# A change to a kernel

A Trainium2 kernel in Tile for eight cores. Each change is traced through the code before it is run; then its result is given, and at the end why.

## The inputs

From the reference program:

~~~python
D_MODEL = 2048
BATCH = 1
SEQ = 256
DEPTH = 1
N_META = 16
BLOCK = 128
PAD = BLOCK - N_META
ATT_WIDTH = D_MODEL // 2
ATT_HEAD_DIM = 64
ATT_Q_HEADS = ATT_WIDTH // ATT_HEAD_DIM
ATT_KV_HEADS = 2
ATT_GROUP = ATT_Q_HEADS // ATT_KV_HEADS
ATT_KV_WIDTH = ATT_KV_HEADS * ATT_HEAD_DIM
WINDOW = 128
ROPE_THETA = 10000.0
RET_WIDTH = D_MODEL - ATT_WIDTH
RET_HEAD_DIM = 256
RET_HEADS = RET_WIDTH // RET_HEAD_DIM
MIX_WIDTH = ATT_WIDTH + RET_WIDTH
SPLITS = [ATT_WIDTH,
          ATT_WIDTH + ATT_KV_WIDTH,
          ATT_WIDTH + 2 * ATT_KV_WIDTH,
          ATT_WIDTH + 2 * ATT_KV_WIDTH + RET_WIDTH,
          ATT_WIDTH + 2 * ATT_KV_WIDTH + 2 * RET_WIDTH,
          ATT_WIDTH + 2 * ATT_KV_WIDTH + 3 * RET_WIDTH]
IN_COLS = ATT_WIDTH + 2 * ATT_KV_WIDTH + 4 * RET_WIDTH
PEER_HEADS = 8
PEER_N_KEYS = 128
PEER_N_EXPERTS = PEER_N_KEYS * PEER_N_KEYS
PEER_D_KEY = 256
PEER_HALF = PEER_D_KEY // 2
PEER_TOPK = 16
PEER_TOKEN_BLOCK = 128
LN_EPS = 1e-5
def setup_float32(seed: int = 0) -> dict:
    key = jax.random.key(0)
    ks = jax.random.split(key, 16)
    nrm = lambda k, shape: jax.random.normal(k, shape, jnp.float32)
    x = nrm(ks[0], (BATCH, SEQ, D_MODEL))
    meta_tokens = nrm(ks[1], (N_META, D_MODEL))
    ln_in_g = 1.0 + 0.02 * nrm(ks[2], (D_MODEL,))
    ln_in_b = 0.02 * nrm(ks[3], (D_MODEL,))
    beta = DEEPNORM_BETA
    col_scale = jnp.concatenate([
        jnp.ones((ATT_WIDTH + ATT_KV_WIDTH,), jnp.float32),
        jnp.full((ATT_KV_WIDTH,), beta, jnp.float32),
        jnp.ones((2 * RET_WIDTH,), jnp.float32),
        jnp.full((RET_WIDTH,), beta, jnp.float32),
        jnp.ones((RET_WIDTH,), jnp.float32)])
    w_in = nrm(ks[4], (DEPTH, D_MODEL, IN_COLS)) * (D_MODEL ** -0.5) * col_scale
    att_sinks = 0.5 * nrm(ks[5], (DEPTH, ATT_Q_HEADS))
    w_out = nrm(ks[6], (DEPTH, MIX_WIDTH, D_MODEL)) * (MIX_WIDTH ** -0.5) * beta
    ln_mix_g = 1.0 + 0.02 * nrm(ks[7], (DEPTH, D_MODEL))
    ln_mix_b = 0.02 * nrm(ks[8], (DEPTH, D_MODEL))
    peer_wq = nrm(ks[9], (DEPTH, D_MODEL, PEER_HEADS * PEER_D_KEY)) * (D_MODEL ** -0.5)
    peer_subkeys = nrm(ks[10], (DEPTH, PEER_HEADS, 2, PEER_N_KEYS, PEER_HALF)) * (PEER_HALF ** -0.5)
    peer_u = nrm(ks[11], (DEPTH, PEER_N_EXPERTS, D_MODEL)) * (D_MODEL ** -0.5)
    peer_v = nrm(ks[12], (DEPTH, PEER_N_EXPERTS, D_MODEL)) * beta
    ln_ffn_g = 1.0 + 0.02 * nrm(ks[13], (DEPTH, D_MODEL))
    ln_ffn_b = 0.02 * nrm(ks[14], (DEPTH, D_MODEL))
    return {"x": x, "meta_tokens": meta_tokens, "ln_in_g": ln_in_g, "ln_in_b": ln_in_b,
            "w_in": w_in, "att_sinks": att_sinks, "w_out": w_out,
            "ln_mix_g": ln_mix_g, "ln_mix_b": ln_mix_b,
            "peer_wq": peer_wq, "peer_subkeys": peer_subkeys, "peer_u": peer_u, "peer_v": peer_v,
            "ln_ffn_g": ln_ffn_g, "ln_ffn_b": ln_ffn_b}
def setup_float32(seed=0):
    import zlib
    import numpy as np
    out = dict(_drawn_inputs(seed))
    spreads = {}
    factors = {'att_sinks': 8.0, 'ln_ffn_g': 2.779, 'ln_ffn_b': 2.788}
    for name, (base, spread) in spreads.items():
        noise = np.random.default_rng([zlib.crc32(name.encode()), seed]).standard_normal(out[name].shape)
        drawn = base * np.exp(spread * noise) if base else spread * noise
        out[name] = __import__('jax').numpy.asarray(drawn.astype(out[name].dtype))
    for name, factor in factors.items():
        out[name] = (out[name] * factor).astype(out[name].dtype)
    return out
def setup_inputs():
    return {k: jnp.asarray(v).astype(jnp.bfloat16) for k, v in setup_float32(0).items()}
~~~

## The kernel

This version passes the check below. Parts that the changes do not touch are left out, as marked.

~~~python
import ml_dtypes
import numpy as np
import concourse.bass as bass
import concourse.tile as tile
from concourse import mybir
BF = mybir.dt.bfloat16
F32 = mybir.dt.float32
U32 = mybir.dt.uint32
A = mybir.AluOpType
AF = mybir.ActivationFunctionType
AX = mybir.AxisListType
GROUPS = [list(range(8))]
# ... lines 13 to 23 left out
def _tables():
# ... lines 25 to 56 left out
    cb = np.concatenate([eighth, sel.reshape(128, 1024)], 1).astype(bf)
# ... lines 58 to 61 left out
    aa = angles(64, np.arange(128) % 32)
    ar = angles(256, np.arange(128))
    cf = np.concatenate([np.cos(aa), np.sin(aa), np.cos(ar), np.sin(ar)], 1).astype(np.float32)
    dec = np.zeros((4, 128, 640), np.float32)
    for h in range(4):
        g = 1.0 - 2.0 ** (-5.0 - h)
        for col, (k0, kn, q0, qn) in zip((0, 256, 512), ((0, 16, 16, 256), (16, 128, 16, 256), (144, 128, 144, 128))):
            rel = (q0 + np.arange(qn))[None, :] - (k0 + np.arange(kn))[:, None]
# ... lines 70 to 75 left out
    return ident.astype(bf), blk, ca, cb, cf, dec, pc
def kernel(tc, ins, outs):
    nc = tc.nc
    id_np, blk_np, ca_np, cb_np, cf_np, dec_np, pc_np = _tables()
# ... lines 80 to 82 left out
    cb_d = nc.inline_tensor(cb_np, name="cbf")
# ... lines 84 to 91 left out
    dma = nc.sync.dma_start
    def vec(k):
        return ins[k][0] if len(ins[k].shape) == 2 else ins[k][:]
    p0_cm = tc.sbuf_pool(name="p0", bufs=1)
    p0 = p0_cm.__enter__()
# ... lines 97 to 101 left out
    pmm = mm_cm.__enter__()
    putr_cm = tc.psum_pool(name="putr", bufs=2)
    putr = putr_cm.__enter__()
    early_cm = tc.sbuf_pool(name="early", bufs=1)
    early = early_cm.__enter__()
    def mm(shape, dtype=F32):
        return pmm.tile(shape, dtype, name="mm", tag="mm")
    def tr(shape, dtype=BF):
        return ptr.tile(shape, dtype, name="tr", tag="tr")
    def wide(name, tag):
        return p0.tile([128, 2048], BF, name=name, tag=tag)
    pid = nc.sync.partition_id()
    hd, kv = pid // 2, pid // 4
    wr = w_in.rearrange("(c p) n -> p c n", p=128)
    E = mybir.EngineType
    order = tc.manual_schedule(engines={E.SP, E.PE, E.DVE, E.Activation, E.Pool})
    order.__enter__()
    xt = [wide(f"x{k}", f"recv{k}") for k in range(2)]
    xm = early.tile([128, 256], BF, name="xm")
    for h in range(2):
        dma(out=xt[0][:, 1024 * h:1024 * h + 1024], in_=x[0:128, 1024 * h:1024 * h + 1024])
    adma = nc.scalar.dma_start
    warm = p0.tile([128, 1], F32, name="warm")
    nc.vector.memset(warm[:], 0.0)
    nc.scalar.activation(warm[:], warm[:], AF.Exp)
    dma(out=xm[:], in_=ins["meta_tokens"].rearrange("t (q f) -> (t q) f", q=8))
    ident_t = p0.tile([128, 128], BF, name="ident")
    adma(out=ident_t[:], in_=id_d[:, :])
    gbrow = p0.tile([16, 2, 128], BF, name="gbrow")
    adma(out=gbrow[:, 0, :], in_=ins["ln_in_g"].rearrange("(c p) -> c p", p=128))
# ... lines 132 to 137 stand in the diff
    for n, k in enumerate(("ln_in_g", "ln_in_b", "ln_mix_g", "ln_mix_b", "ln_ffn_g", "ln_ffn_b")):
        adma(out=gv[:, n, :], in_=vec(k).rearrange("(q f) -> q f", q=8))
# ... lines 140 to 148 stand in the diff
    wkv = early.tile([128, 16, 128], BF, name="wkv")
    waq = early.tile([128, 16, 128], BF, name="waq")
    wrk = p0.tile([128, 16, 256], BF, name="wrk", tag="big0")
    wrq = p0.tile([128, 16, 256], BF, name="wrq", tag="big1")
    wnat = early.tile([128, 16, 384], BF, name="wnat")
    dma(out=wkv[:, :, 0:64], in_=wr[:, :, bass.ds(kv * 64 + 1024, 64)])
    dma(out=wkv[:, :, 64:128], in_=wr[:, :, bass.ds(kv * 64 + 1152, 64)])
    dma(out=waq[:], in_=wr[:, :, bass.ds(pid * 128, 128)])
    ca = early.tile([128, ca_np.shape[1]], BF, name="ca")
    dma(out=ca[:], in_=ca_d[:, :])
    cf = early.tile([128, cf_np.shape[1]], F32, name="cf")
    dma(out=cf[:, 0:544], in_=cf_d[:, 0:544])
    dma(out=wrk[:], in_=wr[:, :, bass.ds(hd * 256 + 2304, 256)])
    dma(out=cf[:, 544:1088], in_=cf_d[:, 544:1088])
    dma(out=wrq[:], in_=wr[:, :, bass.ds(hd * 256 + 1280, 256)])
    dec = early.tile([128, 640], F32, name="dec")
    dma(out=dec[:], in_=dec_d[bass.ds(hd, 1), :, :].rearrange("a p f -> (a p) f"))
    pc = p0.tile([128, 4], F32, name="pc")
    dma(out=pc[:], in_=pc_d[bass.ds(pid, 1), :, :].rearrange("a p f -> (a p) f"))
# ... lines 168 to 185 stand in the diff
    sel = cb[:, 128:1152].rearrange("p (a b) -> p a b", a=8)
    cosa, sina, cosr, sinr = (cf[:, 272 * k:272 * k + 272] for k in range(4))
    neghalf = p0.tile([128, 1], F32, name="neghalf")
    nc.vector.memset(neghalf[:], -0.5)
    ebase = p0.tile([128, 16], F32, name="ebase")
    nc.vector.memset(ebase[:], float(np.exp(np.float64(1.0))))
    def rsqrt_eps(var_ap, name):
        ve = p0.tile([128, 1], F32, name=f"ve_{name}")
        nc.vector.tensor_scalar(ve[:], var_ap, EPS, None, A.add)
        rs = p0.tile([128, 1], F32, name=f"rs_{name}")
        nc.gpsimd.tensor_tensor(rs[:], ve[:], neghalf[:], A.pow)
        return rs
    gbc = p0.tile([128, 2, 16], F32, name="gbc")
    hT = early.tile([128, 16, 272], BF, name="hT")
    class Norm:
        def __init__(self, t, name):
            self.t, self.name = t, name
            self.st = early.tile([128, 4, 6], F32, name=f"st_{name}")
            self.mv = early.tile([128, 2], F32, name=f"mv_{name}")
        def stats(self, ks):
            for k in ks:
                nc.vector.bn_stats(self.st[:, k, :], self.t[:, 512 * k:512 * k + 512])
# ... lines 208 to 210 left out
        def apply(self):
            nc.vector.tensor_scalar(self.t[:], self.t[:], self.mv[:, 0:1], self.rs[:], A.subtract, A.mult)
    class Own:
        def __init__(self, src, name):
            self.src, self.name = src, name
        def local(self):
            st = p0.tile([128, 6], F32, name=f"ost_{self.name}")
            mv = p0.tile([128, 2], F32, name=f"omv_{self.name}")
            nc.vector.bn_stats(st[:], self.src)
            nc.vector.bn_aggr(mv[:], st[:])
            nc.vector.scalar_tensor_tensor(mv[:, 1:2], mv[:, 0:1], mv[:, 0:1], mv[:, 1:2], A.mult, A.add)
            self.mv = mv
        def combine(self):
            self.ps = tr([128, 2], F32)
            nc.tensor.matmul(self.ps[:], lhsT=blkf[:], rhs=self.mv[:], start=True, stop=True)
        def rstd(self):
            m2 = p0.tile([128, 4], F32, name=f"om2_{self.name}")
            nc.vector.tensor_copy(m2[:, 0:2], self.ps[:])
            nc.vector.scalar_tensor_tensor(m2[:, 2:3], m2[:, 0:1], m2[:, 0:1], m2[:, 1:2], A.mult, A.subtract)
            nc.vector.tensor_scalar(m2[:, 3:4], m2[:, 2:3], -1.0, EPS, A.mult, A.add)
            rs = p0.tile([128, 1], F32, name=f"ors_{self.name}")
            nc.gpsimd.tensor_tensor(rs[:], m2[:, 3:4], neghalf[:], A.pow)
            self.mean, self.rs = m2[:, 0:1], rs
        def centre(self, tmp, n):
            nc.vector.scalar_tensor_tensor(tmp, self.src, self.mean, gb[:, n, :], A.subtract, A.mult)
        def scale(self, tmp, dst, n):
            nc.vector.scalar_tensor_tensor(dst, tmp, self.rs[:], gb[:, n + 1, :], A.mult, A.add)
    uT = []
    evac = [0]
    def transpose_u(engines):
        m = len(uT)
        ut = p0.tile([128, 16, 128], BF, name="ut", tag=f"ut{m}")
        uT.append(ut)
        for b in range(2):
            ps = putr.tile([128, 8, 128], BF, name="ups")
            for c in range(8):
                s = 1024 * b + 128 * c
                nc.tensor.transpose(ps[:, c, :], un[m][:, s:s + 128], ident)
            if engines[b] == "v":
                nc.vector.tensor_copy(ut[:, 8 * b:8 * b + 8, :], ps[:])
            else:
                nc.scalar.copy(ut[:, 8 * b:8 * b + 8, :], ps[:])
        load_u()
    def evac_h(dst, ps, c, eng):
        if eng == "a":
            nc.scalar.activation(dst, ps, AF.Identity, bias=gbc[:, 1, c:c + 1], scale=gbc[:, 0, c:c + 1])
        else:
            nc.vector.tensor_scalar(dst, ps, gbc[:, 0, c:c + 1], gbc[:, 1, c:c + 1], A.mult, A.add)
# ... lines 259 to 262 left out
    rk = early.tile([128, 2, 272], BF, name="rk")
    rq = early.tile([128, 2, 256], BF, name="rq")
    av = [None] * 3
    rv = [early.tile([16 if k == 0 else 128, 256], BF, name=f"rv{k}") for k in range(3)]
    gate = [early.tile([128, 128], F32, name=f"gate{j}") for j in range(2)]
    sinkf = p0.tile([128, 4], F32, name="sinkf")
    mixT = [early.tile([128, 2, 128], BF, name=f"mixT{j}") for j in range(2)]
    gb = p0.tile([128, 6, 256], BF, name="gb")
    h_own = [early.tile([128, 256], F32, name=f"h_own{j}") for j in range(2)]
    pre = [p0.tile([128, 256], F32, name=f"pre{j}") for j in range(2)]
    h1 = [p0.tile([128, 256], F32, name=f"h1_{j}") for j in range(2)]
# ... lines 274 to 277 left out
    class KV:
        def __init__(self, j):
            self.j = j
        def proj(self):
            t0, n = cols[self.j]
            ps = mm([128, 144])
            for c in range(16):
                nc.tensor.matmul(ps[:, :n], lhsT=wkv[:, c, :], rhs=hT[:, c, t0:t0 + n], start=c == 0, stop=c == 15)
            self.raw = early.tile([128, 144], BF, name=f"rawkv{self.j}")
            nc.scalar.copy(self.raw[:, :n], ps[:, :n])
        def rotate(self):
            j, raw = self.j, self.raw
            t0, n = cols[j]
            ps2 = mm([128, 2, 144])
            nc.tensor.matmul(ps2[:, 0, :n], lhsT=dupm, rhs=raw[:, :n], start=True, stop=True)
            nc.tensor.matmul(ps2[:, 1, :n], lhsT=rotm, rhs=raw[:, :n], start=True, stop=True)
            a, b = scratch("ra"), scratch("rb")
            nc.vector.tensor_tensor(a[:, :n], ps2[:, 0, :n], cosa[:, t0:t0 + n], A.mult)
            nc.vector.tensor_tensor(b[:, :n], ps2[:, 1, :n], sina[:, t0:t0 + n], A.mult)
            nc.vector.tensor_tensor(kT[:, t0:t0 + n], a[:, :n], b[:, :n], A.add)
            for k, (s0, sn) in (((0, (0, 16)), (1, (16, 128))) if j == 0 else ((2, (0, 128)),)):
                tp = tr([128, 64])
                nc.tensor.transpose(tp[:sn, :], raw[64:128, s0:s0 + sn], ident[64:128, 64:128])
                av[k] = early.tile([128, 64], BF, name=f"av{k}")
                nc.scalar.copy(av[k][:sn, :], tp[:sn, :])
    class Q:
        def __init__(self, j):
            self.j = j
        def proj(self):
            t0 = 16 + 128 * self.j
            self.ps = mm([128, 128])
            for c in range(16):
                nc.tensor.matmul(self.ps[:], lhsT=waq[:, c, :], rhs=hT[:, c, t0:t0 + 128], start=c == 0, stop=c == 15)
            self.raw = early.tile([128, 128], BF, name=f"rawq{self.j}")
            nc.scalar.copy(self.raw[:], self.ps[:])
        def rotate(self):
            t0 = 16 + 128 * self.j
            rot = mm([128, 128])
            nc.tensor.matmul(rot[:], lhsT=perm, rhs=self.raw[:], start=True, stop=True)
            a, b = scratch("ra"), scratch("rb")
            nc.vector.tensor_tensor(a[:, :128], self.ps[:], cosa[:, t0:t0 + 128], A.mult)
            nc.vector.tensor_tensor(b[:, :128], rot[:], sina[:, t0:t0 + 128], A.mult)
            nc.vector.tensor_tensor(qT[:, 128 * self.j:128 * self.j + 128], a[:, :128], b[:, :128], A.add)
    def ret_proj(w, t0, n):
        ps = mm([128, 2, 144])
        for e in range(2):
            for c in range(16):
                nc.tensor.matmul(ps[:, e, :n], lhsT=w[:, c, 128 * e:128 * e + 128], rhs=hT[:, c, t0:t0 + n], start=c == 0, stop=c == 15)
        return ps
    def ret_rope(ps, dst, d0, t0, n):
        a = early.tile([128, 2, 144], F32, name="qa", tag="qa")
        b = early.tile([128, 2, 144], F32, name="qb", tag="qb")
        cs = cosr[:, t0:t0 + n].unsqueeze(1).to_broadcast([128, 2, n])
        sn = sinr[:, t0:t0 + n].unsqueeze(1).to_broadcast([128, 2, n])
        nc.vector.tensor_tensor(a[:, :, :n], ps[:, :, :n], cs, A.mult)
        nc.vector.tensor_tensor(b[:, :, :n], ps[:, :, :n], sn, A.mult)
        nc.vector.tensor_tensor(dst[:, 0, d0:d0 + n], a[:, 0, :n], b[:, 1, :n], A.subtract)
        nc.vector.tensor_tensor(dst[:, 1, d0:d0 + n], a[:, 1, :n], b[:, 0, :n], A.add)
    def rv_proj(j):
        t0 = 16 + 128 * j
        ps = mm([128, 256])
        for c in range(16):
            nc.tensor.matmul(ps[:], lhsT=hT[:, c, t0:t0 + 128], rhs=wnat[:, c, 0:256], start=c == 0, stop=c == 15)
        nc.scalar.copy(rv[1 + j][:], ps[:])
    def rg_proj(j):
        t0 = 16 + 128 * j
        ps = mm([128, 128])
        for c in range(16):
            nc.tensor.matmul(ps[:], lhsT=hT[:, c, t0:t0 + 128], rhs=wnat[:, c, 256:384], start=c == 0, stop=c == 15)
        th = early.tile([128, 128], F32, name=f"th{j}")
        nc.scalar.activation(th[:], ps[:], AF.Tanh, scale=0.5)
        nc.vector.scalar_tensor_tensor(gate[j][:], th[:], 1.0, ps[:], A.add, A.mult)
    def rv_meta():
        ps = mm([128, 2, 16])
        for e in range(2):
            for c in range(16):
                nc.tensor.matmul(ps[:, e, :], lhsT=wnat[:, c, 128 * e:128 * e + 128], rhs=hT[:, c, 0:16], start=c == 0, stop=c == 15)
        raw = early.tile([128, 2, 16], BF, name="rawm")
        nc.scalar.copy(raw[:], ps[:])
        return raw
    def rv_meta_out(raw):
        tp = tr([16, 2, 128])
        for e in range(2):
            nc.tensor.transpose(tp[:, e, :], raw[:, e, :], ident)
        nc.scalar.copy(rv[0][:], tp[:].rearrange("p a b -> p (a b)"))
    class Att:
# ... lines 364 to 366 left out
        def scores(self):
            j, n, k0 = self.j, self.n, self.k0
            ss = early.tile([128, 2, n], F32, name=f"ss{j}")
            for h in range(2):
                hs = slice(64 * h, 64 * h + 64)
                sc = mm([128, n])
                nc.tensor.matmul(sc[:], lhsT=qT[hs, 128 * j:128 * j + 128], rhs=kT[hs, k0:k0 + n], start=True, stop=True)
                nc.vector.scalar_tensor_tensor(ss[:, h, :], sc[:], 0.125, mask[:, 144 * j:144 * j + n], A.mult, A.add)
            sm = early.tile([128, 12], F32, name=f"sm{j}")
            nc.vector.reduce_max(sm[:, 0:2], ss[:], axis=AX.X)
            nc.vector.scalar_tensor_tensor(sm[:, 2:4], sm[:, 0:2], -1.0, sinkf[:, 2:4], A.mult, A.min)
# ... lines 378 to 383 left out
        def probs(self):
            sm, p = self.sm, self.p
            nc.vector.tensor_tensor(sm[:, 8:10], sm[:, 4:6], sm[:, 6:8], A.add)
            nc.vector.reciprocal(sm[:, 10:12], sm[:, 8:10])
            for h in range(2):
                nc.vector.tensor_scalar(p[:, h, :], p[:, h, :], sm[:, 10 + h:11 + h], None, A.mult)
        def turn(self):
            j, p = self.j, self.p
            pt = tr([128, 2, 2, 128])
            self.sp = ((0, 16, 0), (16, 128, 1)) if j == 0 else ((0, 128, 1), (128, 128, 2))
            for a, (s0, sn, k) in enumerate(self.sp):
                for h in range(2):
                    nc.tensor.transpose(pt[:sn, a, h, :], p[:, h, s0:s0 + sn], ident)
            pts = early.tile([128, 2, 2, 128], BF, name=f"pts{j}")
            if j == 0:
                nc.vector.tensor_copy(pts[:16, 0, :, :], pt[:16, 0, :, :])
                nc.vector.tensor_copy(pts[:, 1, :, :], pt[:, 1, :, :])
            else:
                nc.vector.tensor_copy(pts[:], pt[:])
            self.pts = pts
        def out(self):
            o = mm([128, 128])
            for h in range(2):
                for a, (s0, sn, k) in enumerate(self.sp):
                    nc.tensor.matmul(o[64 * h:64 * h + 64, :], lhsT=av[k][:sn, :], rhs=self.pts[:sn, a, h, :], start=a == 0, stop=a == 1)
            nc.scalar.copy(mixT[self.j][:, 0, :], o[:])
    class Ret:
        def __init__(self, j):
            self.j = j
        def scores(self):
            j = self.j
            js = slice(128 * j, 128 * j + 128)
            at = early.tile([128, 3, 128], BF, name=f"at{j}")
            ps = mm([128, 3, 128])
            for k, (t0, n) in enumerate(spans[:2 + j]):
                for e in range(2):
                    nc.tensor.matmul(ps[:n, k, :], lhsT=rk[:, e, t0:t0 + n], rhs=rq[:, e, js], start=e == 0, stop=e == 1)
            nc.vector.tensor_tensor(at[:16, 0, :], ps[:16, 0, :], dec[:16, js], A.mult)
            d0 = 256 + 128 * j
            nc.vector.tensor_tensor(at[:, 1:2 + j, :].rearrange("p a b -> p (a b)"), ps[:, 1:2 + j, :].rearrange("p a b -> p (a b)"), dec[:, d0:d0 + 128 + 128 * j], A.mult)
            self.at = at
        def values(self):
            j = self.j
            ps = mm([128, 256])
            for k, (t0, n) in enumerate(spans[:2 + j]):
# ... lines 429 to 436 left out
            nc.vector.tensor_scalar(o1[:], ps[:, 0:128], pc[:, 1:2], None, A.mult)
            nc.vector.scalar_tensor_tensor(o1[:], ps[:, 128:256], pc[:, 2:3], o1[:], A.mult, A.add)
            self.o1 = o1
        def gated(self):
            j, o1 = self.j, self.o1
            nc.vector.scalar_tensor_tensor(o1[:], o1[:], self.mv[:, 0:1], gate[j][:], A.subtract, A.mult)
            ob = early.tile([128, 128], BF, name=f"ob_{j}")
            nc.vector.tensor_scalar(ob[:], o1[:], self.rs[:], 0.5, A.mult, A.mult)
            rT = tr([128, 128])
            nc.tensor.transpose(rT[:], ob[:], ident)
            nc.vector.tensor_copy(mixT[j][:, 1, :], rT[:])
    def make_gb():
        for n in range(3):
            ps = mm([128, 2, 256])
            for k in range(2):
                nc.tensor.matmul(ps[:, k, :], lhsT=eighth[:8, :], rhs=gv[:, 2 * n + k, :], start=True, stop=True)
            nc.scalar.copy(gb[:, 2 * n:2 * n + 2, :], ps[:])
# ... lines 454 to 458 left out
    def fold(j, base, out):
        ps = tr([128, 256], F32)
        for q in range(8):
            nc.tensor.matmul(ps[:], lhsT=sel[:, q, :], rhs=recv[j][:, 256 * q:256 * q + 256], start=q == 0, stop=q == 7)
        nc.vector.scalar_tensor_tensor(out, base, ALPHA, ps[:], A.mult, A.add)
    def w_out_tile(j):
        part[j] = wide(f"mp{j}", f"part{j}")
        recv[j] = wide(f"mr{j}", f"recv{j}")
        for d in range(4):
            ps = mm([128, 512])
            for k in range(2):
                nc.tensor.matmul(ps[:], lhsT=mixT[j][:, k, :], rhs=wo[k][:, 512 * d:512 * d + 512], start=k == 0, stop=k == 1)
            if d % 2:
                nc.vector.tensor_copy(part[j][:, 512 * d:512 * d + 512], ps[:])
            else:
                nc.scalar.copy(part[j][:, 512 * d:512 * d + 512], ps[:])
        exchange(j)
    n0, n1, nm = Norm(xt[0], "x0"), Norm(xt[1], "x1"), Own(xm[:], "xm")
# ... lines 477 to 496 stand in the diff
    for f in range(2):
        nc.tensor.transpose(mps[:, f, :], xmn[:, 128 * f:128 * f + 128], ident)
    for g in (1, 0, 3, 2):
        for c in range(4 * g, 4 * g + 4):
            evac_h(hT[:, c, 16:144], hps[g][:, c % 4, :], c, "va"[g % 2])
# ... lines 502 to 508 stand in the diff
    kv0, kv1, q0, q1 = KV(0), KV(1), Q(0), Q(1)
    a0, a1, r0, r1 = Att(0), Att(1), Ret(0), Ret(1)
# ... lines 511 to 575 stand in the diff
        if stage == 0:
            h1_norm.o[j] = Own(pre[j][:], f"mix{j}")
            h1_norm.o[j].local()
            h1_norm.o[j].combine()
            return
        o = h1_norm.o[j]
        o.rstd()
        o.centre(pre[j][:], 2)
        o.scale(pre[j][:], h1[j][:], 2)
        h1_norm.hb[j] = [p0.tile([128, 256], BF, name=f"h1b{j}{k}") for k in range(2)]
        nc.vector.tensor_copy(h1_norm.hb[j][0][:], h1[j][:])
        nc.vector.tensor_tensor(h1_norm.hb[j][1][:], h1[j][:], h1_norm.hb[j][0][:], A.subtract)
    h1_norm.o, h1_norm.hb = [None, None], [None, None]
    def h1_send(j, k):
        hb = h1_norm.hb[j][k]
        ps = tr([128, 2, 128])
        for f in range(2):
# ... lines 593 to 628 stand in the diff
    nc.gpsimd.iota(iota_i2[:], pattern=[[1, 128], [0, 16]], base=0, channel_multiplier=0, allow_small_or_imprecise_dtypes=True)
    iota_m = late.tile([128, 16, 128], BF, name="iota_m")
    nc.gpsimd.iota(iota_m[:], pattern=[[1, 16], [0, 128]], base=0, channel_multiplier=0, allow_small_or_imprecise_dtypes=True)
    class Route:
        def __init__(self, j):
            self.j = j
        def q(self):
            self.qps = [mm([128, 128]) for _ in range(2)]
            for k in range(2):
                for p in range(2):
                    for c in range(16):
                        nc.tensor.matmul(self.qps[p][:], lhsT=wqs[c // 8][:, c % 8, 128 * p:128 * p + 128], rhs=h1g[self.j][k][:, :, c, :], start=k + c == 0, stop=k == 1 and c == 15)
            self.qhl = late.tile([128, 2, 2, 128], BF, name=f"qhl{self.j}")
            for p in range(2):
                nc.vector.tensor_copy(self.qhl[:, 0, p, :], self.qps[p][:])
                nc.vector.tensor_tensor(self.qhl[:, 1, p, :], self.qps[p][:], self.qhl[:, 0, p, :], A.subtract)
        def scores(self):
            sps = mm([128, 2, 128])
            for p in range(2):
                for k in range(2):
                    nc.tensor.matmul(sps[:, p, :], lhsT=self.qhl[:, k, p, :], rhs=skT[:, p, :], start=k == 0, stop=k == 1)
            self.s0 = late.tile([128, 2, 128], F32, name=f"s0{self.j}")
            nc.vector.tensor_copy(self.s0[:], sps[:])
        def topk(self):
            j, s0 = self.j, self.s0
            s1 = late.tile([128, 2, 128], F32, name=f"s1{j}", tag=f"scr{j}")
            tv = late.tile([128, 2, 16], F32, name=f"tv{j}")
            ti = late.tile([128, 2, 16], U32, name=f"ti{j}")
# ... lines 657 to 662 left out
            cand = late.tile([128, 16, 16], F32, name=f"cand{j}")
            nc.vector.tensor_tensor(cand[:], tv[:, 0, :].unsqueeze(2).to_broadcast([128, 16, 16]), tv[:, 1, :].unsqueeze(1).to_broadcast([128, 16, 16]), A.add)
            cf2 = cand[:].rearrange("p a b -> p (a b)")
            cand1 = late.tile([128, 256], F32, name=f"cand1{j}", tag=f"cnd{j}")
            fv = late.tile([128, 16], F32, name=f"fv{j}")
            fi = late.tile([128, 16], U32, name=f"fi{j}")
# ... lines 669 to 674 left out
            ge = late.tile([128, 16], F32, name=f"ge{j}")
# ... lines 676 to 680 left out
            ab = late.tile([128, 2, 16], U32, name=f"ab{j}")
            nc.vector.tensor_single_scalar(ab[:, 0, :], fi[:], 4, A.logical_shift_right)
            nc.vector.tensor_single_scalar(ab[:, 1, :], fi[:], 15, A.bitwise_and)
            tif = late.tile([128, 2, 16], F32, name=f"tif{j}")
            nc.vector.tensor_copy(tif[:], ti[:])
            abf = late.tile([128, 2, 16], F32, name=f"abf{j}")
            nc.vector.tensor_copy(abf[:], ab[:])
            pkt = late.tile([128, 3, 16], BF, name=f"pkt{j}")
            idf = late.tile([128, 2, 16], F32, name=f"idf{j}")
            oh = [late.tile([128, 16, 16], F32, name=f"oh{j}{p}", tag=(f"scr{j}", f"cnd{j}")[p]) for p in range(2)]
            for p in range(2):
                nc.vector.tensor_tensor(oh[p][:], abf[:, p, :].unsqueeze(2).to_broadcast([128, 16, 16]), iota16[:].unsqueeze(1).to_broadcast([128, 16, 16]), A.is_equal)
            for p in range(2):
                nc.vector.tensor_tensor(oh[p][:], oh[p][:], tif[:, p, :].unsqueeze(1).to_broadcast([128, 16, 16]), A.mult)
            for p in range(2):
                nc.vector.reduce_sum(idf[:, p, :], oh[p][:], axis=AX.X)
            sm = late.tile([128, 4], F32, name=f"rsm{j}")
            nc.vector.reduce_sum(sm[:, 1:2], ge[:], axis=AX.X)
            nc.vector.tensor_copy(pkt[:, 0:2, :], idf[:])
            nc.vector.reciprocal(sm[:, 2:3], sm[:, 1:2])
            nc.vector.tensor_scalar(pkt[:, 2, :], ge[:], sm[:, 2:3], None, A.mult)
            self.pkt = pkt
        def send(self):
            j = self.j
            tp = tr([16, 3, 128])
            for k in range(3):
# ... lines 707 to 719 stand in the diff
        if m < 3:
            t = stage.tile([128, 2048], BF, name="un")
        elif m < 8:
            t = late.tile([128, 2048], BF, name=f"v{m}")
        else:
# ... lines 725 to 740 stand in the diff
            am = late.tile([128, 16, 128], BF, name=f"am{j}")
            i1l = late.tile([128, 128], BF, name=f"i1l{j}")
            nc.vector.tensor_scalar(i1l[:], rt[:, 0:128], pc[:, 0:1], None, A.subtract)
            nc.vector.tensor_tensor(am[:], i1l[:].unsqueeze(1).to_broadcast([128, 16, 128]), iota_m[:], A.is_equal)
            nc.vector.tensor_tensor(am[:], am[:], rt[:, 256:384].unsqueeze(1).to_broadcast([128, 16, 128]), A.mult)
            self.am = am
        def onehot(self, k):
            bm = late.tile([128, 128, 16], BF, name="bm", tag=f"bm{k % 3}")
            nc.vector.tensor_tensor(bm[:], self.rt[:, 128 + 16 * k:144 + 16 * k].unsqueeze(1).to_broadcast([128, 128, 16]), iota_i2[:], A.is_equal)
# ... lines 750 to 768 stand in the diff
            nc.scalar.copy(part[j][:, 512 * d:512 * d + 256], ps[:, 0:256])
            nc.vector.tensor_copy(part[j][:, 512 * d + 256:512 * d + 512], ps[:, 256:512])
        else:
            nc.scalar.copy(part[j][:, 512 * d:512 * d + 512], ps[:])
    class Finish:
        def __init__(self, j):
            self.j = j
        def first(self):
            j = self.j
            fold(j, h1[j][:], pre[j][:])
            self.o = Own(pre[j][:], f"ffn{j}")
            self.o.local()
        def second(self):
            j, o = self.j, self.o
            o.combine()
            o.rstd()
            o.centre(pre[j][:], 4)
            yb = late.tile([128, 256], BF, name=f"yb{j}")
            o.scale(pre[j][:], yb[:], 4)
            ev = late.tile([128, 8, 256], BF, name=f"every{j}", tag=f"am{j}")
            with tc.collective(replica_groups=GROUPS, shared_outs=[ev[:]], sems=1) as cc:
                (sem,) = cc.sems
                inc = cc.remote_dma_broadcast_einops(ev[:], yb[:], remote_sem=sem, repeat="R p f -> S p R f")
                cc.wait_inc(sem, inc, acquire=[ev[:]])
# ... lines 793 to 827 stand in the diff
    def hook(k):
        ga1.scatter(k)
        if k + 2 < 8:
            ga1.onehot(k + 2)
        if k % 2:
            ga1.weight(k // 2)
    for d in range(4):
        stage_b(0, d, hook)
    exchange(0)
    stage_b(1, 0)
    stage_b(1, 1)
    f0.first()
    stage_b(1, 2)
    f0.second()
    stage_b(1, 3)
    exchange(1)
    f1.first()
# ... lines 845 to 848 left out
~~~

## The check

Each version is built for the chip and then run in the instruction-level simulator with its race detector on. The run must end, and the outputs must be finite and agree with the reference within bounds. A version can fail by a data race, a semaphore race, a deadlock, NaN or inf, wrong values, a read of memory that it has not written, or a refusal by the build. The simulator fills memory that was never written with NaN and refuses most reads of bytes that still belong to an earlier tile. Tile gives a tile its slot at its first write; tiles of one tag take their slots in the order in which the code first writes them, while other ready work may be reordered; a deadlock over slots is found when the kernel is built. The race detector takes semaphore waits and drains, with what follows from them, as order. Queue order serves between TensorE's matmuls and transposes, except in the row-tile case below; on another engine it does not order a compute instruction's write after an earlier compute instruction's read, whatever the distance. It also counts as data races, when nothing orders them, two engines on one PSUM bank and 32-partition quadrant, reads included; two matmuls from different row tiles of one tiling mode into one bank and quadrant; and two Pool instructions in which different Q7 cores both read or both write the same 16 partitions, the cores being counted from each operand's start partition. A wait on an engine's compute instruction covers its earlier compute instructions. Most reads of SBUF or PSUM bytes last written under another tensor's name are refused, padding included.

## Change 1, to the kernel above

~~~diff
--- before.py
+++ after.py
@@ -132,6 +132,8 @@
     adma(out=gbrow[:, 1, :], in_=ins["ln_in_b"].rearrange("(c p) -> c p", p=128))
     blkf = p0.tile([128, 128], F32, name="blkf")
     adma(out=blkf[:], in_=blk_d[:, :])
+    cb = p0.tile([128, cb_np.shape[1]], BF, name="cb")
+    adma(out=cb[:, 0:128], in_=cb_d[:, 0:128])
     sink = p0.tile([128, 2], BF, name="sink")
     adma(out=sink[:], in_=ins["att_sinks"][:, :].to_broadcast([128, 2]))
     gv = p0.tile([8, 6, 256], BF, name="gv", tag="part0")
@@ -140,9 +142,10 @@
     for h in range(2):
         dma(out=xt[1][:, 1024 * h:1024 * h + 1024], in_=x[128:256, 1024 * h:1024 * h + 1024])
     un = []
+    NAT = 3
     def load_u():
         m = len(un)
-        if m < 16:
+        if m < NAT:
             t = stage.tile([128, 2048], BF, name="un")
             dma(out=t[:], in_=u[128 * m:128 * m + 128, :])
             un.append(t)
@@ -168,18 +171,16 @@
     xo = [early.tile([128, 256], BF, name=f"xo{j}") for j in range(2)]
     for j in range(2):
         dma(out=xo[j][:], in_=x[bass.ds(pid * 16 + 128 * j, 16), :].rearrange("t (q f) -> (t q) f", q=8))
-    cb = p0.tile([128, cb_np.shape[1]], BF, name="cb")
-    dma(out=cb[:, 0:128], in_=cb_d[:, 0:128])
     dma(out=wnat[:, :, 0:256], in_=wr[:, :, bass.ds(hd * 256 + 3328, 256)])
     dma(out=wnat[:, :, 256:384], in_=wr[:, :, bass.ds(pid * 128 + 4352, 128)])
     wo = [early.tile([128, 2048], BF, name=f"wo{k}") for k in range(2)]
     dma(out=wo[0][:], in_=w_out[bass.ds(pid * 128, 128), :])
     dma(out=wo[1][:], in_=w_out[bass.ds(pid * 128 + 1024, 128), :])
-    for k in range(3):
-        load_u()
     dma(out=cb[:, 128:1152], in_=cb_d[:, 128:1152])
     skr = p0.tile([128, 2, 128], BF, name="skr")
     dma(out=skr[:], in_=sk.rearrange("a n c -> n a c"))
+    for k in range(NAT):
+        load_u()
     ident = ident_t[:]
     dupm, rotm, perm, mask = ca[:, 0:128], ca[:, 128:256], ca[:, 256:384], ca[:, 384:784]
     eighth = cb[:, 0:128]
@@ -477,20 +478,20 @@
     n0.stats(range(4))
     n0.rstd()
     nm.local()
-    nm.combine()
     g_ps = putr.tile([128, 2, 16], BF, name="ups")
     for k in range(2):
         nc.tensor.transpose(g_ps[:, k, :], gbrow[:, k, :], ident[:16, :16])
-    nc.vector.tensor_copy(gbc[:], g_ps[:])
+    nm.combine()
     n0.apply()
     nm.rstd()
+    nc.vector.tensor_copy(gbc[:], g_ps[:])
+    make_gb()
     hps = []
     for g in range(4):
         ps = mm([128, 4, 128], BF)
         for c in range(4 * g, 4 * g + 4):
             nc.tensor.transpose(ps[:, c % 4, :], xt[0][:, 128 * c:128 * c + 128], ident)
         hps.append(ps)
-    n1.stats(range(2))
     xmn = early.tile([128, 256], BF, name="xmn")
     nc.vector.tensor_scalar(xmn[:], xm[:], nm.mean, nm.rs[:], A.subtract, A.mult)
     mps = tr([128, 2, 128])
@@ -502,7 +503,7 @@
     hm = early.tile([128, 16, 16], F32, name="hm")
     nc.vector.tensor_tensor(hm[:].rearrange("p (k f) t -> p f k t", f=2), mps[:].rearrange("p f (t k) -> p f k t", k=8), gbc[:, 0, :].rearrange("p (k f) -> p f k", f=2).unsqueeze(3).to_broadcast([128, 2, 8, 16]), A.mult)
     nc.vector.tensor_tensor(hT[:, :, 0:16], hm[:], gbc[:, 1, :].unsqueeze(2).to_broadcast([128, 16, 16]), A.add)
-    n1.stats(range(2, 4))
+    n1.stats(range(4))
     n1.rstd()
     nc.vector.tensor_copy(sinkf[:, 0:2], sink[:])
     nc.vector.tensor_scalar(sinkf[:, 2:4], sink[:], -1.0, None, A.mult)
@@ -511,65 +512,66 @@
     kv0.proj()
     n1.apply()
     q0.proj()
+    kv0.rotate()
     hps = []
     for g in range(4):
         ps = mm([128, 4, 128], BF) if g < 2 else putr.tile([128, 4, 128], BF, name="ups")
         for c in range(4 * g, 4 * g + 4):
             nc.tensor.transpose(ps[:, c % 4, :], xt[1][:, 128 * c:128 * c + 128], ident)
         hps.append(ps)
+    q0.rotate()
+    rkp0 = ret_proj(wrk, 0, 144)
+    a0.scores()
     for g in (0, 2, 1, 3):
         for c in range(4 * g, 4 * g + 4):
             evac_h(hT[:, c, 144:272], hps[g][:, c % 4, :], c, "va"[g % 2])
-    kv0.rotate()
-    q0.rotate()
+    a0.probs()
     kv1.proj()
-    a0.scores()
+    a0.turn()
+    ret_rope(rkp0, rk, 0, 0, 144)
     q1.proj()
+    a0.out()
+    rqp0 = ret_proj(wrq, 16, 128)
     kv1.rotate()
-    a0.probs()
+    ret_rope(rqp0, rq, 0, 16, 128)
     q1.rotate()
-    rkp0 = ret_proj(wrk, 0, 144)
-    a0.turn()
     a1.scores()
     rkp1 = ret_proj(wrk, 144, 128)
-    a0.out()
-    ret_rope(rkp0, rk, 0, 0, 144)
+    r0.scores()
+    raw = rv_meta()
+    rv_proj(0)
+    rv_meta_out(raw)
     a1.probs()
+    r0.values()
+    rg_proj(0)
+    ret_rope(rkp1, rk, 144, 144, 128)
     a1.turn()
-    ret_rope(rkp1, rk, 144, 144, 128)
-    rqp0 = ret_proj(wrq, 16, 128)
+    rqp1 = ret_proj(wrq, 144, 128)
+    r0.gated()
     a1.out()
-    ret_rope(rqp0, rq, 0, 16, 128)
-    rqp1 = ret_proj(wrq, 144, 128)
-    r0.scores()
+    w_out_tile(0)
     ret_rope(rqp1, rq, 128, 144, 128)
-    make_gb()
     oj = [Own(xo[j][:], f"in{j}") for j in range(2)]
+    r1.scores()
+    rv_proj(1)
     for j in range(2):
         oj[j].local()
         oj[j].combine()
-    r1.scores()
     for j in range(2):
         oj[j].rstd()
     for j in range(2):
         oj[j].centre(h_own[j][:], 0)
         oj[j].scale(h_own[j][:], h_own[j][:], 0)
-    raw = rv_meta()
-    rv_proj(0)
-    rv_meta_out(raw)
-    r0.values()
-    rv_proj(1)
-    rg_proj(0)
+    rg_proj(1)
     r1.values()
-    r0.gated()
-    rg_proj(1)
-    w_out_tile(0)
+    transpose_u("aa")
+    fold(0, h_own[0][:], pre[0][:])
     r1.gated()
     w_out_tile(1)
     wq_r = wq.rearrange("(c p) n -> p c n", p=128)
     wqs = [p0.tile([128, 8, 256], BF, name=f"wqs{k}", tag=f"wq{'AB'[k]}") for k in range(2)]
     for k in range(2):
-        dma(out=wqs[k][:], in_=wq_r[:, 8 * k:8 * k + 8, :])
+        adma(out=wqs[k][:], in_=wq_r[:, 8 * k:8 * k + 8, :])
     h1a = [p0.tile([128, 2, 8, 16, 16], BF, name=f"h1g{j}", tag=f"big{j}") for j in range(2)]
     h1g = [[h1a[j][:, k, :, :, :] for k in range(2)] for j in range(2)]
     def h1_norm(j, stage):
@@ -593,36 +595,40 @@
             nc.tensor.transpose(ps[:, f, :], hb[:, 128 * f:128 * f + 128], ident)
         ht = p0.tile([128, 16, 16], BF, name=f"h1t{j}{k}")
         nc.vector.tensor_copy(ht[:].rearrange("p (q f) t -> p f q t", f=2), ps[:].rearrange("p f (t q) -> p f q t", q=8))
+        h1_send.ht[j, k] = ht
         g = h1g[j][k]
         with tc.collective(replica_groups=GROUPS, shared_outs=[g], sems=1) as cc:
             (sem,) = cc.sems
             inc = cc.remote_dma_broadcast_einops(g.rearrange("p r c t -> p r (c t)"), ht[:].rearrange("p c t -> p (c t)"), remote_sem=sem, repeat="R p f -> S p R f")
             cc.wait_inc(sem, inc, acquire=[g])
+    h1_send.ht = {}
     nc.scalar.activation(warm[:], warm[:], AF.Gelu)
-    transpose_u("av")
-    transpose_u("av")
-    fold(0, h_own[0][:], pre[0][:])
     h1_norm(0, 0)
     transpose_u("aa")
     h1_norm(0, 1)
     h1_send(0, 0)
     h1_send(0, 1)
+    transpose_u("aa")
     fold(1, h_own[1][:], pre[1][:])
     early_cm.__exit__(None, None, None)
     late_cm = tc.tile_pool(name="late", bufs=1, reuse_waits="tile")
     late = late_cm.__enter__()
     h1_norm(1, 0)
-    transpose_u("aa")
-    h1_norm(1, 1)
-    h1_send(1, 0)
-    h1_send(1, 1)
     skT = late.tile([128, 2, 128], BF, name="skT")
     ps = tr([128, 2, 128])
     for k in range(2):
         nc.tensor.transpose(ps[:, k, :], skr[:, k, :], ident)
-    nc.vector.tensor_copy(skT[:], ps[:])
-    for m in range(4):
-        transpose_u("av")
+    nc.scalar.copy(skT[:], ps[:])
+    h1_norm(1, 1)
+    h1_send(1, 0)
+    h1_send(1, 1)
+    for m in range(NAT, 16):
+        uT.append(p0.tile([128, 16, 128], BF, name="ut", tag=f"ut{m}"))
+    for i, (j, k) in enumerate(((0, 0), (0, 1), (1, 0), (1, 1))):
+        nc.gpsimd.tensor_copy(h1_send.ht[j, k][:, 0, 0:1], h1g[j][k][:, 0, 0, 0:1])
+        nc.gpsimd.tensor_copy(uT[NAT][:, 0, i:i + 1], h1_send.ht[j, k][:, 0, 0:1])
+    for m in range(NAT, 16):
+        nc.sync.dma_start_transpose(out=uT[m][:], in_=u[128 * m:128 * m + 128, :])
     iota16 = late.tile([128, 16], F32, name="iota16")
     nc.gpsimd.iota(iota16[:], pattern=[[1, 16]], base=0, channel_multiplier=0, allow_small_or_imprecise_dtypes=True)
     iota_i2 = late.tile([128, 128, 16], BF, name="iota_i2")
@@ -707,13 +713,12 @@
                 nc.tensor.transpose(tp[:, k, :], self.pkt[:, k, :], ident)
             rsend = late.tile([16, 384], BF, name=f"rsend{j}")
             nc.vector.tensor_copy(rsend[:], tp[:].rearrange("p a b -> p (a b)"))
-            rt = late.tile([128, 384], BF, name=f"rt_{j}")
+            rt = self.rt
             with tc.collective(replica_groups=GROUPS, shared_outs=[rt[:]], sems=1) as cc:
                 (sem,) = cc.sems
                 inc = cc.remote_dma_broadcast_einops(rt[:], rsend[:], remote_sem=sem, repeat="R p f -> S (R p) f")
                 cc.wait_inc(sem, inc, acquire=[rt[:]])
-            self.rt = rt
-    aT = [late.tile([128, 16, 128], BF, name=f"aT{j}") for j in range(2)]
+    aT = late.tile([128, 16, 2, 128], BF, name="aT")
     vt = []
     def load_v():
         m = len(vt)
@@ -725,16 +730,24 @@
             t = p0.tile([128, 2048], BF, name=f"v{m}", tag=f"ut{m - 8}")
         dma(out=t[:], in_=v[128 * m:128 * m + 128, :])
         vt.append(t)
-    def stage_a(j, m2):
-        ps = mm([128, 2, 128])
-        for m in (2 * m2, 2 * m2 + 1):
-            for c in range(16):
-                nc.tensor.matmul(ps[:, m % 2, :], lhsT=uT[m][:, c, :], rhs=h1g[j][0][:, :, c, :], start=c == 0, stop=c == 15)
-        nc.scalar.activation(aT[j][:, 2 * m2:2 * m2 + 2, :], ps[:], AF.Gelu)
+    aps = {}
+    def stage_a(j, m):
+        if m == 0 and j == 0:
+            t = putr.tile([128, 2, 2, 128], F32, name="ups")
+            aps[0], aps[1] = t[:, 0, :, :], t[:, 1, :, :]
+        elif m == 2 and j == 0:
+            aps[m] = putr.tile([128, 2, 128], F32, name="ups")
+        elif m not in aps:
+            aps[m] = mm([128, 2, 128])
+        for c in range(16):
+            nc.tensor.matmul(aps[m][:, j, :], lhsT=uT[m][:, c, :], rhs=h1g[j][0][:, :, c, :], start=c == 0, stop=c == 15)
+        if j == 1:
+            nc.scalar.activation(aT[:, m, :, :], aps[m][:, :, :], AF.Gelu)
     class Gates:
         def __init__(self, j):
             self.j = j
             self.bm = {}
+            self.ps = {}
         def first(self, rt):
             j = self.j
             self.rt = rt
@@ -750,19 +763,19 @@
             self.bm[k] = bm
         def scatter(self, k):
             if k % 2 == 0:
-                self.ps = putr.tile([128, 32, 16], F32, name="ups")
+                self.ps[k // 2] = putr.tile([128, 32, 16], F32, name="ups")
             for t in range(16):
-                nc.tensor.matmul(self.ps[:, 16 * (k % 2) + t, :], lhsT=self.bm[k][:, :, t], rhs=self.am[:, :, 16 * k + t], start=True, stop=True)
+                nc.tensor.matmul(self.ps[k // 2][:, 16 * (k % 2) + t, :], lhsT=self.bm[k][:, :, t], rhs=self.am[:, :, 16 * k + t], start=True, stop=True)
         def weight(self, g):
-            w = aT[self.j][:, :, 32 * g:32 * g + 32]
-            nc.vector.tensor_tensor(w, self.ps[:].rearrange("p t m -> p m t"), w, A.mult)
+            w = aT[:, :, self.j, 32 * g:32 * g + 32]
+            nc.vector.tensor_tensor(w, self.ps[g][:].rearrange("p t m -> p m t"), w, A.mult)
     def stage_b(j, d, hook=None):
         if d == 0:
             part[j] = wide(f"fp{j}", f"part{j}")
             recv[j] = wide(f"fr{j}", f"recv{j}")
         ps = mm([128, 512])
         for m in range(16):
-            nc.tensor.matmul(ps[:], lhsT=aT[j][:, m, :], rhs=vt[m][:, 512 * d:512 * d + 512], start=m == 0, stop=m == 15)
+            nc.tensor.matmul(ps[:], lhsT=aT[:, m, j, :], rhs=vt[m][:, 512 * d:512 * d + 512], start=m == 0, stop=m == 15)
             if hook and m % 8 == 7:
                 hook(2 * d + m // 8)
         if d == 3:
@@ -793,35 +806,52 @@
             dma(out=out[128 * j:128 * j + 128, :].rearrange("(r t) (q f) -> (t q) r f", r=8, q=8), in_=ev[:])
     ro0, ro1, ga0, ga1, f0, f1 = Route(0), Route(1), Gates(0), Gates(1), Finish(0), Finish(1)
     ro0.q()
-    stage_a(0, 0)
+    for m in range(2):
+        stage_a(0, m)
     ro0.scores()
+    stage_a(0, 2)
     ro0.topk()
-    for m in range(1, 4):
-        transpose_u("aa")
+    ro1.q()
+    stage_a(1, 0)
+    stage_a(1, 1)
+    ro1.scores()
+    stage_a(1, 2)
+    ro1.topk()
+    flag = late.tile([128, 16], BF, name="flag")
+    for m in range(NAT, 16):
+        nc.gpsimd.tensor_copy(flag[:, m:m + 1], uT[m][:, 0, 0:1])
+    for r in (ro0, ro1):
+        r.rt = late.tile([128, 384], BF, name=f"rt_{r.j}")
+        nc.gpsimd.tensor_copy(r.rt[:, NAT:16], flag[:, NAT:16])
+    for m in range(3, 13):
         stage_a(0, m)
-    ro1.q()
-    transpose_u("aa")
-    stage_a(0, 4)
-    ro1.scores()
-    transpose_u("aa")
+        stage_a(1, m)
     ro0.send()
-    ro1.topk()
-    for m in range(5, 8):
-        transpose_u("aa")
-        stage_a(0, m)
+    ro1.send()
+    for k in range(16):
         load_v()
     ga0.first(ro0.rt)
-    ro1.send()
-    for m2 in range(8):
-        ga0.onehot(m2)
-        if m2 % 2:
-            ga0.scatter(m2 - 1)
-            ga0.scatter(m2)
-            ga0.weight(m2 // 2)
-        stage_a(1, m2)
-        load_v()
-        if m2 >= 3:
-            load_v()
+    ga0.onehot(0)
+    stage_a(0, 13)
+    stage_a(1, 13)
+    ga0.onehot(1)
+    ga0.scatter(0)
+    stage_a(0, 14)
+    ga0.scatter(1)
+    ga0.onehot(2)
+    stage_a(1, 14)
+    ga0.onehot(3)
+    ga0.scatter(2)
+    stage_a(0, 15)
+    ga0.scatter(3)
+    stage_a(1, 15)
+    ga0.weight(0)
+    ga0.weight(1)
+    for k in range(4, 8):
+        ga0.onehot(k)
+        ga0.scatter(k)
+        if k % 2:
+            ga0.weight(k // 2)
     ga1.first(ro1.rt)
     ga1.onehot(0)
     ga1.onehot(1)
~~~

### Trace

1. The hunks in order.
- `cb` is allocated earlier, and columns 0:128 load on the ACT queue.
- `NAT = 3` limits `load_u` to three tiles.
- The `cb` load leaves the SP list, and the three `load_u` calls move behind `skr`.
- The `gbc` copy moves, `make_gb()` moves to the start, and `n1.stats` is merged.
- The attention and retention calls are reordered over tags `mm`, `tr`, `ups`.
- `wqs` loads go to the ACT queue.
- `h1_send` keeps `ht`, three `transpose_u` remain, and `uT[3..15]` come from `dma_start_transpose` behind four pairs of Pool copies.
- `rt` is allocated outside `send`. `aT` becomes one `[128,16,2,128]` tile.
- `stage_a` works on one m per call, with `aps`. `Gates.ps` becomes a dictionary. The tail is reordered, with `flag` added.

2. Are `cb`, `gv` and `gb` written before use? `make_gb` reads `eighth`, which is `cb[:, 0:128]`, and `gv`. Both loads come earlier in the code, so the matmuls wait for them. `sel` needs columns 128:1152, loaded on SP before the first `fold`. `gv` has tag `part0`, and its next user is `part[0]` in `w_out_tile(0)`, far behind `make_gb`. Closed.

3. Does moving the `gbc` copy leave a reader in front? The readers are `evac_h` and `hm`, both later. `g_ps` holds one `ups` slot until then, and nothing else takes `ups` before the xt[1] groups. Closed.

4. How many `mm` slots are live? The bufs line is left out, but the passing code allocates four in the first `hps` loop before it evacuates any, so there are likely at least four. It also holds q0.ps, hps0 and hps1, then takes one for `kv0.rotate` and one for `rot`. With four slots a strict rotation would have failed there, so a freed slot is taken.
- New: `make_gb` takes three, each freed by its scalar copy. The four `hps` follow.
- `q0.proj` holds 1. `kv0.rotate` takes 2 and frees it. hps0 and hps1 give 3, and `rot` gives 4. The three vector ops then free q0.ps and `rot`.
- `rkp0` gives 3, and `sc` of head 0 gives 4. The second `sc` waits for the vector read of the first, which precedes it in code. Maximum four, no cycle.

5. Does `a0.scores` or `rkp0` read unwritten columns, now that they stand in front of the evacuation of 144:272? `ret_proj(wrk, 0, 144)` reads `hT` columns 0:144, written by the first evacuation and by `hm`. `a0.scores` reads `qT` 0:128 from `q0.rotate` and `kT` 0:144 from `kv0.rotate`. `kv1.proj` follows the evacuation. Closed.

6. The middle of the reordering. `rqp0` reads `hT` 16:144. With q1.ps, `rqp0` and the `ps2` of `kv1.rotate`, three slots are live. `r0.scores` needs `rk` 0:144 and `rq` 0:128, both written. `r0.values` follows `rv_meta_out` and `rv_proj(0)`. `r0.gated` follows `rg_proj(0)`. `w_out_tile(0)` needs both halves of `mixT[0]`, from `a0.out` and `r0.gated`, both earlier. Its `recv0` slot was xt[0], last read by the first transposes. `r1.scores` follows both ropes, and `r1.values` follows `rv_proj(1)`. `w_out_tile(1)` follows `a1.out` and `r1.gated`. Closed.

7. Does `transpose_u` run past `un`? It is called three times, with m = 0, 1, 2, against three loaded tiles, and the trailing `load_u` finds m = 3 and does nothing. Then `uT` gets indices 3..15 with tags `ut3`..`ut15`, the same sixteen tags as before. The new tile `flag` costs 32 bytes, and `aT` is 8 KiB either way. No space sum is needed.

8. Are the transposes kept apart from remote writes? The Trainium skill's DMA and hang pages warn that crossbar transposes beside remote writes can hang. Pool copies `h1g[j][k][:, 0, 0, 0:1]` (after arrival) into `ht[:, 0, 0:1]` (a write after the send reads it), then into `uT[NAT][:, 0, i:i + 1]`. The transpose of m = 3 overwrites those bytes, so it waits; m = 4..15 issue behind it on SP. Both `exchange` results are consumed by `fold` before. Outgoing `rt` traffic: `flag[:, m:m + 1]` reads every `uT[m]`, and `rt[:, 3:16]` is written from `flag`, so the collective on `rt` waits for all thirteen transposes. A peer that has finished may signal this core, but it transposes no longer, so no cycle closes.

9. Are those operands legal and initialised? `ht` is [128,16,16], and the source slice is [128,1]. Pool touches SBUF only, and all operands start at partition 0, so each Q7 core stays on its own 16 partitions. Pool-to-Pool dependences get semaphores from Tile. `flag` columns 3..15 are written before the read of 3:16. Column 0 of `ht` is not read as data again. Closed.

10. The local write of `rt` against the peers' writes: `shared_outs=[rt[:]]` makes the collective depend on earlier accesses to `rt`, as with the reused `recv` slots that also had local readers. All 384 columns are then written by the eight senders, so the Pool bytes do not survive.

11. Shape of the transpose: source 128 rows by 2048, bf16, in DRAM; destination [128,16,128] in SBUF. `stage_a` needs `uT[m][p, c, e] = u[e, 128c + p]`, the 2048 transposed rows split as (c p). The dtype is 2 bytes, the rows are a multiple of 16, and SP is a legal issuer. The builder's reading of a 3-D destination is not printed; the row order p within c is the natural one.

12. PSUM in `stage_a`. The tile t is [128,2,2,128] F32, 2048 bytes, one bank, holding m = 0 and 1; aps[2] takes the other `ups` slot. Does a later `start` destroy an open group? The order in t's bank is (0,0), (0,1), (1,0), (1,1), each running c = 0..15 to completion. The PSUM page says `first_mm` clears bits, not data, so finished sums stay. The Gelu read of t[:,0] against the matmuls into t[:,1] is serialised by Tile, being one bank of one tensor. For m = 3..15 the mm tile sees j = 0, then j = 1, then Gelu.

13. The `ups` slots in the gates. `scatter(0)` takes t's freed slot, and `scatter(2)` takes that of aps[2]. `weight(0)` and `weight(1)` come before `scatter(4)`. For k = 4..7 one slot per pair is used. The `bm` tags: `onehot(3)` needs the slot of bm 0, whose reader `scatter(0)` precedes it; `onehot(4)` needs bm 1, read by `scatter(1)`. No cycle.

14. `weight(0)` reads `aT[:, :, 0, 0:32]` for all sixteen m; the last Gelu is in `stage_a(1, 15)`, just before it. Both operands are [128,16,32]. `ga1.weight` touches index j = 1, while `stage_b(0, …)` reads j = 0, so the elements are disjoint; even a coarse dependence points backwards.

15. `load_v`: v8..v15 take `ut0`..`ut7`, last read by `stage_a(…, 7)`, which precedes the sixteen loads. v0..v2 take the `un` slots, read long before.

16. Weighing. No printed line gives a race, a slot cycle or a lost value. The riskiest new access is the transpose writing `uT[3..15]` beside remote traffic, closed by the copies through `ht` and `uT[NAT]` in front and `flag` and `rt` behind. The residual doubt is the builder's layout for the 3-D transpose and the four `mm` slots at `rot`. The forecast is a pass.

Verdict before the run: it passes the check (chance of passing: 77 in 100).

### Result

The version passed the check.

## Why change 1 passed

A near version deadlocked:

~~~text
concourse.bass_interp.DeadlockException: Deadlock detected!
Tile mm_1323 (needed by I-1340, InstMatmult from kernel.py::646) is waiting for a slot of tag 'mm' (without tag= or offset=, a tile's tag is its name) of pool 'pmm' (bufs=4); all of that tag's slots are held by mm_1216, mm_1233, mm_1257, mm_1322.
Tile v8_1893 (needed by I-1894, InstDMACopy from kernel.py::731) is waiting for a slot of tag 'ut0' of pool 'p0' (bufs=1); all of that tag's slots are held by ut_903.
If the tiles on a line above must be live at the same time, raise bufs= for their tag or give some of them another tag.
[cut]
~~~

From that version to this one:

~~~diff
--- before.py
+++ after.py
@@ -733,10 +733,15 @@
     aps = {}
     def stage_a(j, m):
-        if m not in aps:
+        if m == 0 and j == 0:
+            t = putr.tile([128, 2, 2, 128], F32, name="ups")
+            aps[0], aps[1] = t[:, 0, :, :], t[:, 1, :, :]
+        elif m == 2 and j == 0:
+            aps[m] = putr.tile([128, 2, 128], F32, name="ups")
+        elif m not in aps:
             aps[m] = mm([128, 2, 128])
         for c in range(16):
             nc.tensor.matmul(aps[m][:, j, :], lhsT=uT[m][:, c, :], rhs=h1g[j][0][:, :, c, :], start=c == 0, stop=c == 15)
         if j == 1:
-            nc.scalar.activation(aT[:, m, :, :], aps[m][:], AF.Gelu)
+            nc.scalar.activation(aT[:, m, :, :], aps[m][:, :, :], AF.Gelu)
     class Gates:
         def __init__(self, j):
~~~

The near version ran out of PSUM slots. The message gives `pmm` (bufs=4), and in `stage_a` a tile stays held from the j = 0 matmuls until the Gelu in the j = 1 call.

`stage_a(0, 0)`, `stage_a(0, 1)` and `stage_a(0, 2)` come before `ro1.q()`, and their j = 1 calls come after it. In the near version each took a tile from `mm([128, 2, 128])`, so three slots stayed held. `ro1.q()` allocates two more `qps` tiles, and both are read only after all its matmuls. That makes five live tiles against four slots. The message fits: line 646, counted from the diff's line numbers, is the matmul in `Route.q`, so `mm_1323` is the second `qps`, and the holders `mm_1216`, `mm_1233`, `mm_1257` and `mm_1322` are the three open `stage_a` tiles and the first `qps`. The waiting `v8_1893` likely follows, because `ut_903` is still to be read by the blocked `stage_a` calls.

Here `t = putr.tile([128, 2, 2, 128], F32, name="ups")` puts m = 0 and 1 in 2048 bytes, and m = 2 takes the other of two `ups` slots. `ro1.q()` then needs two of four free `mm` slots. Both `ups` slots are released by the Gelus before `ga0.scatter(0)` and `ga0.scatter(2)` need them.

The rule comes from the message: tiles live together must fit the slots of their tag.

On a chip. No chip run of this version is shown, and a pass in the simulator leaves that open.

The trace in hindsight. The forecast was right, but the deciding count was never made. Step 12 placed m = 0 and 1 in one bank and m = 2 in the other `ups` slot, checking only accumulation and the shared bank. It did not count `mm` at `ro1.q()`: 3 + 2 = 5 without that placement, 2 with it. Step 4 says the passing code "also holds q0.ps, hps0 and hps1, then takes one for kv0.rotate and one for rot"; there the evacuation of both `hps` tiles stands before `kv0.rotate()`, so they need not be held. The step's inference that a strict rotation would have failed there does not follow either, because the vector op of `q0.rotate` that reads q0.ps last does not need `rot`. Its new-order count, maximum four, holds. Step 16 named "the four `mm` slots at `rot`" as the doubt and missed `ro1.q()`. Steps 4 and 11 rested on left-out or unprinted facts: the message gives bufs=4, and the pass settles the transpose layout for the simulator only.

To carry over. When a loop is split so that accumulators stay open across another routine, count the live tiles of each PSUM tag at that routine's allocations. Then check that any second pool used for them is free again before its next user.
